# A change to a kernel

A Trainium2 kernel in Tile. Each change is traced through the code before it is run; then its result is given, and at the end why.

## The inputs

From the reference program:

~~~python
D_MODEL = 1024
BATCH = 1
SEQ = 1024
DEPTH = 2
N_MIXERS = 2
N_HGRN_LAYERS = (DEPTH + 1) // 2
N_MLA_LAYERS = DEPTH // 2
RMS_EPS = 1e-6
HGRN_EXPAND = 128
HGRN_HEADS = D_MODEL // HGRN_EXPAND
HGRN_VDIM = D_MODEL // HGRN_HEADS
HGRN_CHUNK = 64
MLA_HEADS = D_MODEL // 128
MLA_NOPE = 128
MLA_ROPE = 64
MLA_QK_HEAD = MLA_NOPE + MLA_ROPE
MLA_V_HEAD = 128
MLA_Q_LORA = D_MODEL // 4
MLA_KV_LORA = D_MODEL // 4
ROPE_THETA = 10000.0
Q_BLOCK = 128
D_FF = 2816
FFN_CONV = 3
kernel_name = "hybrid_hgrn2_mla_convffn_trunk"
_drawn_inputs = setup_inputs
def setup_inputs(seed: int = 0) -> dict:
    key = jax.random.key(seed)
    ks = iter(jax.random.split(key, 32))
    def nrm(shape, scale):
        return jax.random.normal(next(ks), shape, jnp.float32) * scale
    def gain(shape):
        return 1.0 + 0.02 * jax.random.normal(next(ks), shape, jnp.float32)
    D = D_MODEL
    x = jax.random.normal(next(ks), (BATCH, SEQ, D), jnp.float32)
    offsets = jax.random.randint(next(ks), (BATCH, 1), 0, 4096, dtype=jnp.int32)
    positions = offsets + jnp.arange(SEQ, dtype=jnp.int32)[None, :]
    return {
        "x": x,
        "positions": positions,
        "norm_mix": gain((DEPTH, D)),
        "norm_ffn": gain((DEPTH, D)),
        "hgrn_w_in": nrm((N_HGRN_LAYERS, D, 4 * D), D ** -0.5),
        "hgrn_lower_bounds": nrm((N_HGRN_LAYERS, HGRN_HEADS * HGRN_EXPAND), 0.1),
        "hgrn_out_norm": gain((N_HGRN_LAYERS, HGRN_VDIM)),
        "hgrn_w_out": nrm((N_HGRN_LAYERS, D, D), D ** -0.5),
        "mla_w_in": nrm((N_MLA_LAYERS, D, MLA_Q_LORA + MLA_KV_LORA + MLA_ROPE), D ** -0.5),
        "mla_q_a_norm": gain((N_MLA_LAYERS, MLA_Q_LORA)),
        "mla_w_q_up": nrm((N_MLA_LAYERS, MLA_Q_LORA, MLA_HEADS * MLA_QK_HEAD), MLA_Q_LORA ** -0.5),
        "mla_kv_a_norm": gain((N_MLA_LAYERS, MLA_KV_LORA)),
        "mla_w_kv_up": nrm((N_MLA_LAYERS, MLA_KV_LORA, MLA_HEADS * (MLA_NOPE + MLA_V_HEAD)), MLA_KV_LORA ** -0.5),
        "mla_q_norm": gain((N_MLA_LAYERS, MLA_QK_HEAD)),
        "mla_k_norm": gain((N_MLA_LAYERS, MLA_QK_HEAD)),
        "mla_w_out": nrm((N_MLA_LAYERS, MLA_HEADS * MLA_V_HEAD, D), (MLA_HEADS * MLA_V_HEAD) ** -0.5),
        "ffn_w_up": nrm((DEPTH, D, 2 * D_FF), D ** -0.5),
        "ffn_conv_w": nrm((DEPTH, FFN_CONV, 2 * D_FF), FFN_CONV ** -0.5),
        "ffn_conv_b": nrm((DEPTH, 2 * D_FF), 0.01),
        "ffn_w_down": nrm((DEPTH, D_FF, D), D_FF ** -0.5),
    }
def setup_inputs(seed=0):
    import zlib
    import numpy as np
    out = dict(_drawn_inputs(seed))
    spreads = {}
    factors = {'norm_mix': 2.998,
     'norm_ffn': 3.091,
     'hgrn_out_norm': 4.29,
     'mla_q_a_norm': 8.0,
     'mla_kv_a_norm': 8.0,
     'mla_q_norm': 8.0,
     'mla_k_norm': 8.0,
     'ffn_conv_b': 6.061}
    for name, (base, spread) in spreads.items():
        noise = np.random.default_rng([zlib.crc32(name.encode()), seed]).standard_normal(out[name].shape)
        drawn = base * np.exp(spread * noise) if base else spread * noise
        out[name] = __import__('jax').numpy.asarray(drawn.astype(out[name].dtype))
    for name, factor in factors.items():
        out[name] = (out[name] * factor).astype(out[name].dtype)
    return out
~~~

## The kernel

This version passes the check below. Parts that the changes do not touch are left out, as marked.

~~~python
from contextlib import ExitStack
import numpy as np
import concourse.bass as bass
import concourse.tile as tile
from concourse import mybir
from concourse.masks import make_identity
from concourse._compat import with_exitstack
F32 = mybir.dt.float32
F32R = mybir.dt.float32r
BF16 = mybir.dt.bfloat16
I32 = mybir.dt.int32
U8 = mybir.dt.uint8
AF = mybir.ActivationFunctionType
ALU = mybir.AluOpType
AX = mybir.AxisListType
PSUM = bass.MemoryType.PSUM
P = 128
D = 1024
S = 1024
HF = 512
KD = D // P
HEADS = 8
DFF = 2816
NFF = DFF // P
EPS = 1e-6
ROPE = 64
QK = 192
LEVELS = (1, 2, 4, 8, 16, 32)
PC = {}
# ... lines 30 to 34 left out
NPC = _n
NEG = -1e30
MAGIC = 12582912.0
RSQRT_SEED = float(np.float32(6.245059016440429e18))
def _parts(value, bits, n):
    out = []
    rest = np.longdouble(value)
    for _ in range(n):
        e = int(np.floor(np.log2(float(rest))))
        unit = np.longdouble(2.0) ** (e - bits + 1)
        p = np.floor(rest / unit) * unit
        out.append(float(p))
        rest = rest - p
    return out
@with_exitstack
def trunk_kernel(ctx: ExitStack, tc: tile.TileContext, x, pos, par, gout, cst, msk, w_hin, w_hout,
# ... lines 51 to 53 left out
    const = ctx.enter_context(tc.tile_pool(name="const", bufs=1))
    xpool = ctx.enter_context(tc.tile_pool(name="xpool", bufs=1))
    hpool = ctx.enter_context(tc.tile_pool(name="hpool", bufs=1))
    wpool = ctx.enter_context(tc.tile_pool(name="wpool", bufs=3))
    tpool = ctx.enter_context(tc.tile_pool(name="tpool", bufs=2))
    psg = ctx.enter_context(tc.tile_pool(name="psg", bufs=2, space=PSUM))
    def ps_mm():
        return psg.tile([P, HF], F32, tag="mm", name="ps_mm")
    def ps_misc(tag="misc"):
        return psg.tile([P, HF], F32, tag=tag, name="ps_misc", bufs=1 if tag == "misc" else 2)
    def ps_wo():
        return psg.tile([P, HF], F32, tag="wo", name="ps_wo")
    xflat = [xpool.tile([P, KD * HF], F32, tag=f"x{hf}", name=f"x{hf}") for hf in range(2)]
    xt = [t.rearrange("p (k n) -> p k n", k=KD) for t in xflat]
    xs = nc.dram_tensor("x_spill", (2, P, KD, HF), F32).ap()
    acts = nc.dram_tensor("act_spill", (NFF, P, S), F32).ap()
    def fetch_w(src):
        raw = wpool.tile([P, 1024], F32, tag="wraw", name="wraw", bufs=2)
        nc.sync.dma_start(out=raw, in_=src)
        return raw
    prm = const.tile([P, NPC], F32, name="prm")
    nc.sync.dma_start(out=prm, in_=par)
    first = []
    for k in range(0, KD, 2):
        nc.sync.dma_start(out=xt[0][:, k:k + 2, :], in_=x[0][:, k:k + 2, :])
        if k < 4:
            first.append(fetch_w(w_hin[8 - 4 * k]))
    ident = const.tile([P, P], F32, name="ident")
    make_identity(nc, ident)
    ones = const.tile([P, 2], F32, name="ones")
    pool.memset(ones, 1.0)
    ones_r = const.tile([P, P], F32R, name="ones_r")
    pool.memset(ones_r.bitcast(F32), 1.0)
    identb = const.tile([P, P], BF16, name="identb")
    make_identity(nc, identb)
    cmask = const.tile([P, P], BF16, name="cmask")
# ... lines 90 to 92 left out
    fold = const.tile([P, 2, 64], F32, name="fold")
# ... lines 94 to 97 left out
    cs = const.tile([P, 4], F32, name="cs")
    masks = const.tile([P, len(LEVELS), 64], U8, name="masks")
    rope_t = const.tile([P, 2, HF], F32, name="rope_t")
    def pcol(name, i):
        c = PC[name] + i
        return prm[:, c:c + 1]
    def split(src, hi, lo, lo_eng=pool, hi_eng=act):
        if hi_eng is act:
            act.copy(out=hi, in_=src)
        else:
            dve.tensor_copy(out=hi, in_=src)
        lo_eng.tensor_tensor(out=lo, in0=src, in1=hi.bitcast(F32), op=ALU.subtract)
    def load_w(src, tag="w", wp=None, bufs=3, eng=pool):
        lo_eng = dve if first else eng
        raw = first.pop(0) if first else fetch_w(src)
        hi = (wp or wpool).tile([P, 1024], F32R, tag=tag + "hi", name="whi", bufs=bufs)
        lo = (wp or wpool).tile([P, 1024], F32R, tag=tag + "lo", name="wlo", bufs=bufs)
        split(raw, hi, lo, lo_eng=lo_eng)
        return hi, lo
    def v3(ap, a):
        return ap.rearrange("p (a b) -> p a b", a=a)
    def acc3(ps, steps):
        n = len(steps)
        for i, (lh, ll, rh, rl) in enumerate(steps):
            pe.matmul(ps, lhsT=lh, rhs=rh, start=(i == 0), stop=False)
            pe.matmul(ps, lhsT=lh, rhs=rl, start=False, stop=False)
            pe.matmul(ps, lhsT=ll, rhs=rh, start=False, stop=(i == n - 1))
    def rsqrt(v, y, z):
        dve.tensor_scalar(out=y.bitcast(I32), in0=v.bitcast(I32), scalar1=1, scalar2=0x3fffffff,
                          op0=ALU.logical_shift_right, op1=ALU.bitwise_xor)
        dve.tensor_scalar(out=y, in0=y, scalar1=RSQRT_SEED, scalar2=None, op0=ALU.mult)
        for _ in range(3):
            dve.tensor_tensor(out=z, in0=y, in1=y, op=ALU.mult)
            dve.scalar_tensor_tensor(out=z, in0=z, scalar=-0.5, in1=v, op0=ALU.mult, op1=ALU.mult)
            dve.scalar_tensor_tensor(out=y, in0=z, scalar=1.5, in1=y, op0=ALU.add, op1=ALU.mult)
    def token_sums(groups, tag="misc"):
        ps = ps_misc(tag)
        n = 4 * len(groups)
        for gi, sqs in enumerate(groups):
            for t in range(4):
                c = 2 * (4 * gi + t)
                for i, sq in enumerate(sqs):
                    pe.matmul(ps[:, c:c + 2], lhsT=sq[:, t * P:(t + 1) * P], rhs=ones[0:sq.shape[0], 0:2],
                              start=(i == 0), stop=(i == len(sqs) - 1))
        return ps[:, 0:2 * n].rearrange("p (t two) -> p t two", two=2)[:, :, 0]
    def token_rstd(groups, n, extra=None, tag="misc", name="st_y", vname="st_v"):
        sums = token_sums(groups, tag)
        w = 4 * len(groups)
        v = tpool.tile([P, w], F32, tag=vname, name="st_v", bufs=2 if vname == "st_v" else 1)
        y = tpool.tile([P, w], F32, tag=name, name="st_y", bufs=2 if name == "st_y" else 1)
        z = tpool.tile([P, w], F32, tag="st_z", name="st_z")
        if extra is None:
            dve.tensor_scalar(out=v, in0=sums, scalar1=1.0 / n, scalar2=EPS, op0=ALU.mult, op1=ALU.add)
        else:
            dve.scalar_tensor_tensor(out=v, in0=sums, scalar=1.0 / n, in1=extra, op0=ALU.mult, op1=ALU.add)
        rsqrt(v, y, z)
        return (y, v) if vname != "st_v" else y
    def diag(y, lo_eng):
        yh = tpool.tile([P, 4], F32R, tag="yh", name="yh")
        yl = tpool.tile([P, 4], F32, tag="yl", name="yl")
        dve.tensor_copy(out=yh, in_=y)
        dve.tensor_tensor(out=yl, in0=y, in1=yh.bitcast(F32), op=ALU.subtract)
        dg = tpool.tile([P, 2, 4, P], F32R, tag="diag", name="dg", bufs=1)
        for i, (eng, src) in enumerate(((dve, yh.bitcast(F32)), (lo_eng, yl))):
            eng.tensor_tensor(out=dg[:, i], in0=ident[:, None, :].broadcast_to([P, 4, P]),
                              in1=src[:, :, None].broadcast_to([P, 4, P]), op=ALU.mult)
        return dg
    def bcast(y, tag="misc", lo_eng=pool):
        dg = diag(y, lo_eng)
        ps = ps_misc(tag)
        for i in range(2):
            pe.matmul(ps, lhsT=ones_r, rhs=dg[:, i].rearrange("p a b -> p (a b)"), start=(i == 0), stop=(i == 1))
        return ps
    def token_scale(hf):
        acc = tpool.tile([P, HF], F32, tag="acc", name="acc", bufs=1)
        acc2 = tpool.tile([P, 2 * HF], F32, tag="diag", name="acc2", bufs=1)[:, 0:HF]
        act.activation(out=acc2, in_=xt[hf][:, 0, :], func=AF.Square)
        for k in range(1, KD):
            if k == 4:
                act.activation(out=acc, in_=xt[hf][:, k, :], func=AF.Square)
                continue
            sq = tpool.tile([P, HF], F32, tag="sq", name="sq")
            act.activation(out=sq, in_=xt[hf][:, k, :], func=AF.Square)
            if k < 4:
                pool.tensor_tensor(out=acc2, in0=acc2, in1=sq, op=ALU.add)
            else:
                dve.tensor_tensor(out=acc, in0=acc, in1=sq, op=ALU.add)
        dve.tensor_tensor(out=acc, in0=acc, in1=acc2, op=ALU.add)
        return token_rstd([[acc]], D, name=f"y{hf}", vname=f"v{hf}")
    def spread_scale(hf, y, lo_eng=pool):
        rb = tpool.tile([P, HF], F32, tag=f"rb{hf}", name="rb", bufs=1)
        act.copy(out=rb, in_=bcast(y, lo_eng=lo_eng))
        return rb
    def norm_x(hf, which, layer, spread=True, lo_eng=pool):
        hh = hpool.tile([P, KD, HF], F32R, tag=f"hh{hf}", name="hh")
        hl = hpool.tile([P, KD, HF], F32R, tag=f"hl{hf}", name="hl")
        for k in range(KD):
            xk, gain = xt[hf][:, k, :], pcol(which, 8 * layer + k)
            act.activation(out=hh[:, k, :], in_=xk, func=AF.Identity, scale=gain)
            dve.scalar_tensor_tensor(out=hl[:, k, :], in0=xk, scalar=gain, in1=hh[:, k, :].bitcast(F32),
                                     op0=ALU.mult, op1=ALU.subtract)
        y, v = token_scale(hf)
        if not spread:
            return hh, hl, y, v
        return hh, hl, spread_scale(hf, y, lo_eng), y
    KH = KD // 2
    LO, HI = slice(0, KH), slice(KH, KD)
    def normalize(hf, layer):
        nc.sync.dma_start(out=xs[hf], in_=xt[hf])
        rb = spread_scale(hf, token_scale(hf)[0], dve)
        for k in (0, 4, 1, 5, 2, 6, 3, 7):
            xk = xt[hf][:, k, :]
            dve.scalar_tensor_tensor(out=xk, in0=xk, scalar=pcol("ffn", 8 * layer + k), in1=rb,
                                     op0=ALU.mult, op1=ALU.mult)
    def operand(src, wp, tag):
        t = wp.tile([P, 2, KH, HF], F32R, tag=tag, name="bop", bufs=1)
        split(src, t[:, 0], t[:, 1], lo_eng=dve)
        return t
    def first_half(layer):
        normalize(0, layer)
        return [operand(xt[0][:, LO, :], hpool, "hh0"), operand(xt[0][:, HI, :], hpool, "hl0")]
    def second_half(layer, ep):
        normalize(1, layer)
        b11, b12, b21, b22 = xt[0][:, LO, :], xt[1][:, LO, :], xt[0][:, HI, :], xt[1][:, HI, :]
        f2 = ep.tile([P, KH, HF], F32, tag="e2", name="f2")
        def diff(o, a, b):
            dve.tensor_tensor(out=o, in0=a, in1=b, op=ALU.subtract)
        diff(b11, b12, b11)
        diff(f2, b22, b11)
        t2 = operand(f2, hpool, "hh1")
        t1 = operand(b11, hpool, "hl1")
        diff(b12, b22, b12)
        t3 = operand(b12, ep, "e0")
        r22 = operand(b22, ep, "e1")
        diff(b21, b21, f2)
        t4 = operand(b21, ep, "e2")
        return t1, t2, t3, t4, r22
    def add_x(hf, d, ps):
        dve.tensor_tensor(out=xt[hf][:, d, :], in0=xt[hf][:, d, :], in1=ps, op=ALU.add)
    def hgrn(layer, h):
        with ExitStack() as st:
            tp = st.enter_context(tc.tile_pool(name="g_t", bufs=2))
            early = st.enter_context(tc.tile_pool(name="g_e", bufs=2))
            wv = st.enter_context(tc.tile_pool(name="g_wv", bufs=1))
            wop = st.enter_context(tc.tile_pool(name="g_wo", bufs=2))
            ps = st.enter_context(tc.tile_pool(name="g_ps", bufs=1, space=PSUM))
            lbv = pslice = prm[:, PC["lb"]:PC["lb"] + HEADS]
            sm = [wv.tile([P, HEADS], F32, tag=f"lb{i}", name=f"lb{i}") for i in range(5)]
# ... lines 246 to 253 left out
            def weights(hd):
                wf = load_w(w_hin[8 + hd])
                wq = load_w(w_hin[hd])
                vgh = wv.tile([P, KD, 2 * P], F32R, tag="vgh", name="vgh")
                vgl = wv.tile([P, KD, 2 * P], F32R, tag="vgl", name="vgl")
                for i, src in enumerate((w_hin[16 + hd], w_hin[24 + hd])):
                    raw = vg_first.pop(0) if vg_first else fetch_w(src)
                    split(v3(raw, KD), vgh[:, :, i * P:(i + 1) * P], vgl[:, :, i * P:(i + 1) * P],
                          lo_eng=dve if vg_first else pool)
                wts[hd] = wf, wq, vgh, vgl
            def project(hd, hf, bank=ps_mm):
                wf, wq, vgh, vgl = wts[hd]
                hh, hl, rb, y = h[hf]
                def proj(w):
                    p = bank()
                    acc3(p, [(w[0][:, k * P:(k + 1) * P], w[1][:, k * P:(k + 1) * P], hh[:, k, :], hl[:, k, :])
                             for k in range(KD)])
                    return p
                pf = proj(wf)
                Fg = early.tile([P, HF], F32, tag="F", name="Fg")
                K = tp.tile([P, HF], F32, tag="K", name="K")
                dve.tensor_tensor(out=Fg, in0=pf, in1=rb, op=ALU.mult)
                act.activation(out=K, in_=Fg, func=AF.Sigmoid, scale=-1.0)
                act.activation(out=Fg, in_=Fg, func=AF.Sigmoid)
                pool.tensor_scalar(out=Fg, in0=Fg, scalar1=oml[:, hd:hd + 1], scalar2=lb[:, hd:hd + 1],
                                   op0=ALU.mult, op1=ALU.add)
                pool.tensor_scalar(out=K, in0=K, scalar1=oml[:, hd:hd + 1], scalar2=0.0, op0=ALU.mult, op1=ALU.add)
                pq = proj(wq)
                q = early.tile([P, HF], F32, tag="q", name="q", bufs=1)
                Q = tp.tile([P, HF], F32, tag="Q", name="Q")
                dve.tensor_tensor(out=q, in0=pq, in1=rb, op=ALU.mult)
                act.activation(out=Q, in_=q, func=AF.Sigmoid)
                dve.tensor_tensor(out=q, in0=q, in1=Q, op=ALU.mult)
                dve.tensor_tensor(out=Q, in0=q, in1=Fg, op=ALU.mult)
                v = tp.tile([P, 4, P], F32, tag="v", name="v")
                g = tp.tile([P, 4, P], F32, tag="g", name="g", bufs=3)
                for tt in range(2):
                    pv = ps_mm()
                    for t2 in range(2):
                        t = 2 * tt + t2
                        ts_ = slice(t * P, (t + 1) * P)
                        acc3(pv[:, t2 * 256:(t2 + 1) * 256],
                             [(hh[:, k, ts_], hl[:, k, ts_], vgh[:, k, :], vgl[:, k, :]) for k in range(KD)])
                    p3 = v3(pv, 2)
                    for t2 in range(2):
                        t = 2 * tt + t2
                        yt = y[:, t:t + 1]
                        act.activation(out=v[:, t, :], in_=p3[:, t2, 0:P], func=AF.Identity, scale=yt)
                        act.activation(out=g[:, t, :], in_=p3[:, t2, P:2 * P], func=AF.Sigmoid, scale=yt)
                        dve.scalar_tensor_tensor(out=g[:, t, :], in0=p3[:, t2, P:2 * P], scalar=yt, in1=g[:, t, :],
                                                 op0=ALU.mult, op1=ALU.mult)
                pool.tensor_tensor(out=g, in0=g, in1=goutb[:, None, :].broadcast_to([P, 4, P]), op=ALU.mult)
                return Fg, K, q, Q, v, g
            def recur(hd, hf, prj, state):
                Fg, K, q, Q, v, g = prj
                def scores(qq):
                    sc = ps.tile([P, 4, 64], F32, tag="sc", name="sc", bufs=2)
                    for c in range(4):
                        for b in range(2):
                            sl = slice(c * P + b * 64, c * P + b * 64 + 64)
                            pe.matmul(sc[b * 64:b * 64 + 64, c, :], lhsT=K[:, sl], rhs=qq[:, sl], start=True, stop=True)
                    return sc
                SD = tp.tile([P, 4, 64], F32, tag="SD", name="SD", bufs=1)
                dve.tensor_tensor(out=SD, in0=scores(q), in1=fold[:, None, 0:64].broadcast_to([P, 4, 64]), op=ALU.mult)
                def scale(tot, m):
                    nb = HF // (2 * m)
                    tv = tot.rearrange("p (b two) -> p b two", two=2)
                    Qv = Q.rearrange("p (b two m) -> p b two m", two=2, m=m)
                    Kv = K.rearrange("p (b two m) -> p b two m", two=2, m=m)
                    dve.tensor_tensor(out=Qv[:, :, 1, :], in0=Qv[:, :, 1, :],
                                      in1=tv[:, :, 0:1].broadcast_to([P, nb, m]), op=ALU.mult)
                    pool.tensor_tensor(out=Kv[:, :, 0, :], in0=Kv[:, :, 0, :],
                                       in1=tv[:, :, 1:2].broadcast_to([P, nb, m]), op=ALU.mult)
                    nt = tp.tile([P, nb], F32, tag=f"tot{m}", name=f"tot{m}", bufs=2 if m == 64 else 1)
                    dve.tensor_tensor(out=nt, in0=tv[:, :, 0], in1=tv[:, :, 1], op=ALU.mult)
                    return nt
# ... lines 330 to 334 left out
                sc = ps.tile([P, 4, 64], F32, tag="sc", name="sc64", bufs=2)
# ... lines 336 to 338 left out
                ST = tp.tile([P, 4, P], F32, tag="ST", name="ST", bufs=1)
# ... lines 340 to 344 left out
                pT = ps.tile([P, 4, P], F32, tag="sc", name="pT", bufs=2)
# ... lines 346 to 349 left out
                po = ps.tile([P, 4, P], F32, tag="o", name="po")
                ss = tp.tile([P, 4], F32, tag="ss", name="ss")
                junk = tp.tile([P, P], F32, tag="junk", name="junk", bufs=1)
                for c in range(4):
# ... lines 354 to 357 left out
                    if not (hf == 1 and c == 3):
                        pu = ps.tile([P, P], F32, tag="sc", name="pu", bufs=2)
                        pe.matmul(pu, lhsT=kT[:, c, :], rhs=v[:, c, :], start=True, stop=True)
                        ns = tp.tile([P, P], F32, tag=f"state{hd % 2}", name="state")
# ... lines 362 to 369 left out
                y = tp.tile([P, 4], F32, tag="oy", name="oy")
                z = tp.tile([P, 4], F32, tag="oz", name="oz")
# ... lines 372 to 377 left out
            def flip(g):
                pT2 = ps_misc().rearrange("p (a b) -> p a b", a=4)
                for c in range(4):
                    pe.transpose(pT2[:, c, :], g[:, c, :], ident)
                oh = tp.tile([P, HF], F32R, tag="oh", name="oh")
                ol = tp.tile([P, HF], F32R, tag="ol", name="ol")
                split(pT2.rearrange("p a b -> p (a b)"), oh, ol, lo_eng=dve)
                return oh, ol
            def wout(hf, wo, oh, ol):
                for d in range(KD):
                    p = ps_wo()
                    acc3(p, [(wo[0][:, d * P:(d + 1) * P], wo[1][:, d * P:(d + 1) * P], oh, ol)])
                    add_x(hf, d, p)
# ... lines 391 to 393 left out
            for i, tag in enumerate(("hh1", "hl1")):
                raw = hpool.tile([P, 1024], F32, tag=tag, name="vgraw", padded_shape=[P, KD * HF])
# ... lines 396 to 399 left out
            goutb = wv.tile([P, P], F32, tag="goutb", name="goutb")
            nc.sync.dma_start(out=goutb, in_=gout.partition_broadcast(P))
            nc.sync.dma_start(out=cs, in_=cst)
            mstage = tp.tile([P, len(LEVELS), 64], F32, tag="ST", name="mstage", bufs=1)
# ... lines 404 to 408 left out
            for i, (hd, hf) in enumerate(units):
                if hf == 0:
                    wos[hd] = load_w(w_hout[hd], "wo", wop, 2)
                late = [(pend[0], pend[1], *flip(pend[2]))] if i else []
                g, states[hd] = recur(hd, hf, prj, states.get(hd))
                for w in late:
                    wout(*w)
                pend = (hf, wos[hd], g)
                if i + 1 < len(units):
                    if units[i + 1][0] != hd:
                        weights(units[i + 1][0])
                    prj = project(*units[i + 1])
                if i + 2 == len(units):
                    h2 = first_half(layer)
            wout(pend[0], pend[1], *flip(pend[2]))
            return h2
    def rope_table(tp):
# ... lines 426 to 428 left out
        for hf in range(2):
            pi = tp.tile([P, HF], I32, tag="u", name="pi", bufs=1)
            nc.sync.dma_start(out=pi, in_=pos[hf * HF:(hf + 1) * HF].partition_broadcast(P))
            a = tp.tile([P, HF], F32, tag="y0", name="ang", bufs=1)
            kf = tp.tile([P, HF], F32, tag="y1", name="kf", bufs=1)
# ... lines 434 to 445 left out
    def mla(h):
        with ExitStack() as st:
            tp = st.enter_context(tc.tile_pool(name="m_t", bufs=2))
            mp = st.enter_context(tc.tile_pool(name="m_c", bufs=1))
            pp_ = st.enter_context(tc.tile_pool(name="m_p", bufs=3))
            ps = st.enter_context(tc.tile_pool(name="m_ps", bufs=1, space=PSUM))
            krot = tp.tile([P, 2, HF], F32, tag="krot", name="krot", bufs=1)
            ckv = mp.tile([P, 2, 2, S], F32R, tag="ckv", name="ckv")
            krs = mp.tile([P, 2, 4], F32, tag="krs", name="krs")
            vc = mp.tile([P, 2, 4], F32, tag="vc", name="vc")
            rc = mp.tile([P, 2, 4], F32, tag="rc", name="rc")
            vq = mp.tile([P, 2, 4], F32, tag="vq", name="vq")
            def ps_s():
                return ps.tile([P, HF], F32, tag="s", name="sp", bufs=3)
            def cproj(w, hf, bank=ps_mm):
                p = bank()
                hh, hl = h[hf][:2]
                acc3(p, [(w[0][:, k * P:(k + 1) * P], w[1][:, k * P:(k + 1) * P], hh[:, k, :], hl[:, k, :])
                         for k in range(KD)])
                return p
            def clora(w, dst, gname, hf, v, bank=ps_mm):
# ... lines 467 to 471 left out
                for i, p in enumerate(ps_):
# ... lines 473 to 476 left out
                    sq = (tpool.tile([P, HF], F32, tag="sq", name="csq") if dst is not ckv and hf else
                          tpool.tile([P, HF], F32, tag=f"rb{i}", name="csq", bufs=1))
# ... lines 479 to 486 left out
            def ropek(w, hf):
                p = cproj(w, hf)
                y = h[hf][2]
                kr = tpool.tile([P, HF], F32, tag="acc", name="kr", bufs=1)
                dve.scalar_tensor_tensor(out=kr, in0=p, scalar=pcol("kt", 0), in1=rope_t[:, hf, :],
                                         op0=ALU.mult, op1=ALU.mult)
                sq = tpool.tile([P, HF], F32, tag="sq", name="krsq")
# ... lines 494 to 496 left out
                dve.scalar_tensor_tensor(out=k4, in0=token_sums([[sq[0:64, :]]], tag="wo"), scalar=1.0 / QK, in1=k4,
                                         op0=ALU.mult, op1=ALU.mult)
# ... lines 499 to 502 left out
            def rootc(hf):
                y, v4, r4 = h[hf][2], vc[:, hf, :], rc[:, hf, :]
                z = tpool.tile([P, 8], F32, tag="st_z", name="cz")[:, 0:4]
                rsqrt(v4, r4, z)
                dve.tensor_tensor(out=z, in0=v4, in1=r4, op=ALU.mult)
                dve.tensor_tensor(out=z, in0=z, in1=y, op=ALU.mult)
                dve.tensor_tensor(out=krot[:, hf, :], in0=krot[:, hf, :], in1=bcast(z, tag="wo"), op=ALU.mult)
            def cq_tile():
                return hpool.tile([P, 2, 2, S], F32R, tag="hl0", name="cq")
            wts = {}
            def weights(pr):
                wts["q", pr] = [v3(t, 2).rearrange("p k (h c) -> p k h c", h=2) for t in load_w(w_qup[pr])]
                wts["kv", pr] = [v3(t, 2).rearrange("p k (h c) -> p k h c", h=2) for t in load_w(w_kvup[pr])]
            def lora(w, c, hd, c0, hf):
                p = ps_mm()
                sl = slice(hf * HF, (hf + 1) * HF)
                acc3(p, [(w[0][:, k, hd % 2, c0:c0 + P], w[1][:, k, hd % 2, c0:c0 + P], c[:, 0, k, sl], c[:, 1, k, sl])
                         for k in range(2)])
                return p
            def kproj(hd):
                kgs, sqs = [], []
                for hf in range(2):
                    p = lora(wts["kv", hd // 2], ckv, hd, 0, hf)
                    sq = tpool.tile([P, HF], F32, tag="sq", name="ksq")
                    act.activation(out=sq, in_=p, func=AF.Square)
                    kg = tpool.tile([P, HF], F32, tag=f"rb{hf}", name="kg", bufs=1)
                    act.activation(out=kg, in_=p, func=AF.Identity, scale=pcol("kn", 0))
                    kgs.append(kg)
                    sqs.append([sq])
                return kgs, token_rstd(sqs, QK, krs.rearrange("p a b -> p (a b)"), tag="wo")
            def knorm(hd, kgs, y):
                kk = hpool.tile([P, 4, S], F32R, tag=f"hh{hd % 2}", name="kk")
                for hf in range(2):
                    sl = slice(hf * HF, (hf + 1) * HF)
                    rb = bcast(y[:, 4 * hf:4 * hf + 4], tag="wo")
                    kg = kgs[hf]
                    dve.tensor_tensor(out=kg, in0=kg, in1=rb, op=ALU.mult)
                    split(kg, kk[:, 0, sl], kk[:, 1, sl], lo_eng=dve)
                    kt = tpool.tile([P, HF], F32, tag="acc", name="kt", bufs=1)
                    dve.tensor_tensor(out=kt, in0=krot[:, hf, :], in1=rb, op=ALU.mult)
                    split(kt, kk[:, 2, sl], kk[:, 3, sl])
                return kk
            def qproj(hd, hf):
                qq = tp.tile([P, 3, HF], F32R, tag="q", name="qq")
                pn = lora(wts["q", hd // 2], cq, hd, 0, hf)
                pt = lora(wts["q", hd // 2], cq, hd, P, hf)
                sq = tpool.tile([P, HF], F32, tag="sq", name="qsq")
                act.activation(out=sq, in_=pn, func=AF.Square)
                sq2 = tpool.tile([P, HF], F32, tag="sq", name="qsq2")
                act.activation(out=sq2[0:64, :], in_=pt[0:64, :], func=AF.Square)
                pool.tensor_tensor(out=sq[0:64, :], in0=sq[0:64, :], in1=sq2[0:64, :], op=ALU.add)
                y = token_rstd([[sq]], QK, vq[:, hf, :], tag="wo")
                rq = tp.tile([P, 4], F32, tag="rq", name="rq")
                dve.tensor_scalar(out=rq, in0=y, scalar1=float(QK ** -0.5), scalar2=None, op0=ALU.mult)
                act.activation(out=qq[:, 0, :], in_=pn, func=AF.Identity, scale=pcol("qn", 0))
                dve.scalar_tensor_tensor(out=qq[:, 1, :], in0=pn, scalar=pcol("qn", 0),
                                         in1=qq[:, 0, :].bitcast(F32), op0=ALU.mult, op1=ALU.subtract)
                qt = tp.tile([P, 2, HF], F32, tag="qt", name="qt", bufs=1)
                for i in range(2):
                    rows = slice(64 * i, 64 * i + 64)
                    dve.scalar_tensor_tensor(out=qt[0:64, i, :], in0=pt[rows, :], scalar=pcol("qt", 0)[rows],
                                             in1=rope_t[rows, hf, :], op0=ALU.mult, op1=ALU.mult)
                rot = qt[0:64, 0, :]
                pool.tensor_tensor(out=rot, in0=rot, in1=qt[0:64, 1, :], op=ALU.add)
                act.copy(out=qq[0:64, 2, :], in_=rot)
                pool.tensor_tensor(out=qq[64:P, 2, :], in0=rot, in1=qq[0:64, 2, :].bitcast(F32), op=ALU.subtract)
                return qq, rq
            def vproj(pr):
                vv = hpool.tile([P, 8, 2, 256], F32R, tag="hl1", name="vv")
# ... lines 572 to 586 left out
            def attend(hd, b, kk, vv, qq, rq, oh, ol):
                pts = []
                for j in (2 * b, 2 * b + 1):
# ... lines 590 to 593 left out
                    mx = tp.tile([P, 2], F32, tag="mx", name="mx")
# ... lines 595 to 607 left out
                    nb = tp.tile([P, 1], F32, tag="nb", name="nb")
# ... lines 609 to 612 left out
                    pp = pp_.tile([P, S], F32, tag="p", name="pp")
                    sm = tp.tile([P, 2], F32, tag="sm", name="sm")
# ... lines 615 to 624 left out
                for i in range(b + 1):
# ... lines 626 to 631 left out
                    th = tp.tile([P, 4 * P], F32R, tag="pth", name="th")
                    tl = tp.tile([P, 4 * P], F32R, tag="ptl", name="tl")
# ... lines 634 to 646 left out
                split(po, oh[:, sl], ol[:, sl], lo_eng=dve)
            def wout(hf, wo, o):
                for d in range(KD):
                    p = ps_mm()
                    acc3(p, [(wo[0][:, d * P:(d + 1) * P], wo[1][:, d * P:(d + 1) * P], o[0], o[1])])
                    add_x(hf, d, p)
            def otile():
                return (tp.tile([P, HF], F32R, tag="oh", name="oh"), tp.tile([P, HF], F32R, tag="ol", name="ol"))
# ... lines 655 to 658 left out
            wq.append([pp_.tile([P, S], F32R, tag="p", name="wcq") for _ in range(2)])
# ... lines 660 to 677 left out
            for hd in range(HEADS):
                more = hd + 1 < HEADS
                if more and hd % 2 == 1:
                    weights((hd + 1) // 2)
                o0 = otile()
                attend(hd, 0, kk, vv, *q0, *o0)
                if late:
                    wout(*late)
                wo = load_w(w_mout[hd], "wo", tp, 1)
                if more:
                    kp = kproj(hd + 1)
                attend(hd, 1, kk, vv, *q0, *o0)
                if more:
                    q0 = qproj(hd + 1, 0)
                o1 = otile()
                attend(hd, 2, kk, vv, *q1, *o1)
                wout(0, wo, o0)
                if more:
                    kk2 = knorm(hd + 1, *kp)
                attend(hd, 3, kk, vv, *q1, *o1)
                if not more:
                    h2 = first_half(1)
                late = (1, wo, o1)
                if more:
                    kk = kk2
                    q1 = qproj(hd + 1, 1)
                    if hd % 2 == 1:
                        vv = vproj((hd + 1) // 2)
            wout(*late)
            return h2
    def ffn(layer, h):
        with ExitStack() as st:
            wfp = st.enter_context(tc.tile_pool(name="f_w", bufs=1))
            fps = st.enter_context(tc.tile_pool(name="f_ps", bufs=3, space=PSUM))
            def ps_up():
                return fps.tile([P, HF], F32, tag="up", name="ps_up")
            up_phase(layer, h, wfp, ps_up)
            return down_phase(layer, wfp, ps_up)
    def up_phase(layer, h, wfp, ps_up):
        with ExitStack() as st:
            ep = st.enter_context(tc.tile_pool(name="f_e", bufs=1))
            b11, b21 = h
            us, ys = [[t[:, i * S:(i + 1) * S] for i in range(4)] for t in xflat]
            def combos(j):
                g = fetch_w(w_up[layer][j])
                u = fetch_w(w_up[layer][NFF + j])
                a11, a12, a21, a22 = g[:, 0:HF], g[:, HF:S], u[:, 0:HF], u[:, HF:S]
                def pair(tag="wc", wp=wfp, bufs=3):
                    return [wp.tile([P, S], F32R, tag=tag + x, name="w" + x, bufs=bufs) for x in ("hi", "lo")]
                t1 = pair("w", wpool, 3)
                split(g, *t1, lo_eng=dve)
                t4 = [x[:, 0:HF] for x in pair("w", wpool, 3)]
                split(a22, *t4, lo_eng=dve)
                for o, p, q, op in ((a22, a21, a22, ALU.add), (a21, a11, a21, ALU.subtract),
                                    (a11, a22, a11, ALU.subtract), (a12, a12, a11, ALU.subtract)):
                    dve.tensor_tensor(out=o, in0=p, in1=q, op=op)
                t2 = pair()
                split(g, *t2, lo_eng=dve)
                t3 = pair()
                split(u, *t3, lo_eng=dve)
                def half(t, i):
                    return [x[:, i * HF:(i + 1) * HF] for x in t]
                return dict(a11=half(t1, 0), a12=half(t1, 1), s2=half(t2, 0), s4=half(t2, 1), s3=half(t3, 0),
                            s1=half(t3, 1), a22=t4)
            def product(p, a, b, first=True):
                for k in range(KH):
                    ks = slice(k * P, (k + 1) * P)
                    for n, (l, r) in enumerate(((0, 0), (0, 1), (1, 0))):
                        pe.matmul(p, lhsT=a[l][:, ks], rhs=b[:, r, k, :], start=first and k == 0 and n == 0,
                                  stop=k == KH - 1 and n == 2, skip_group_check=not first)
            def cw(i, ff):
                return pcol("cw", (layer * 3 + i) * 44 + ff)
            def conv(ff, u, y):
                act.activation(out=y, in_=u, func=AF.Identity, scale=cw(2, ff),
                               bias=pcol("cb", layer * 44 + ff))
                for i in (1, 2):
                    dve.scalar_tensor_tensor(out=y[:, i:S], in0=u[:, 0:S - i], scalar=cw(2 - i, ff), in1=y[:, i:S],
                                             op0=ALU.mult, op1=ALU.add)
            def add(dst, p):
                dve.tensor_tensor(out=dst, in0=dst, in1=p, op=ALU.add)
            L, R = slice(0, HF), slice(HF, S)
            ts = {}
            def start(j):
                c = combos(j)
                ug, uu = us[2 * (j % 2)], us[2 * (j % 2) + 1]
                c.update(ug=ug, uu=uu, yb=ps_mm(), wb=ps_wo())
                product(c["yb"], c["a11"], b11)
                product(c["wb"], c["a12"], b21)
                return c
            def opened(c):
                act.copy(out=c["ug"][:, L], in_=c["yb"])
                add(c["ug"][:, L], c["wb"])
            def tail(j, c):
                product(c["zb"], c["a22"], t4, False)
                add(c["uu"][:, L], c["zb"])
                y = ys[2 * (j % 2) + 1]
                conv(NFF + j, c["uu"], y)
                yg = c["yg"]
                dve.tensor_tensor(out=yg, in0=yg, in1=y, op=ALU.mult)
                nc.sync.dma_start(out=acts[j], in_=yg)
            def middle(j, c, prev):
                product(c["yb"], c["s2"], t2, False)
                act.copy(out=c["uu"][:, L], in_=c["yb"])
                if prev is not None:
                    tail(j - 1, prev)
                product(c["yb"], c["s1"], t1, False)
                act.copy(out=c["uu"][:, R], in_=c["yb"])
                c["zb"] = ps_up()
                product(c["zb"], c["s3"], t3)
                add(c["uu"][:, R], c["zb"])
                product(c["yb"], c["s4"], r22, False)
                act.copy(out=c["ug"][:, R], in_=c["yb"])
                yg = ys[2 * (j % 2)]
                conv(j, c["ug"], yg)
                act.activation(out=yg, in_=yg, func=AF.Silu)
                c["yg"] = yg
            c0, c1 = start(0), start(1)
            t1, t2, t3, t4, r22 = second_half(layer, ep)
            opened(c0)
            opened(c1)
            middle(0, c0, None)
            middle(1, c1, c0)
            prev = c1
            for j in range(2, NFF):
                c = start(j)
                opened(c)
                middle(j, c, prev)
                prev = c
            tail(NFF - 1, prev)
    def down_phase(layer, wfp, ps_up):
        with ExitStack() as st:
            tp = st.enter_context(tc.tile_pool(name="f_t", bufs=1))
            ring = None
            h2 = []
            for hf in range(2):
                nc.sync.dma_start(out=xt[hf], in_=xs[hf])
            for hf in range(2):
                ring = hpool.tile([P, 2, KH, HF], F32R, tag=f"hl{hf}", name="ring")
                acc = [ps_mm(), ps_mm(), ps_wo(), ps_wo(), ps_up(), ps_up(), ps_up()]
                if hf == 1 and layer == 0:
                    h2.append(norm_x(0, "mix", 1, spread=False))
                acc.append(ps_misc())
                late = 3 if hf == 1 and layer == 0 else 0
                held = []
                def mm(j, d, w, a):
                    for n, (l, r) in enumerate(((0, 0), (0, 1), (1, 0))):
                        pe.matmul(acc[d], lhsT=w[l][:, d * P:(d + 1) * P], rhs=a[:, r], start=j == 0 and n == 0,
                                  stop=j == NFF - 1 and n == 2)
                for j in range(NFF):
                    w = load_w(w_down[layer][j], eng=dve)
                    raw = tpool.tile([P, HF], F32, tag=f"rb{j % 2}", name="araw", bufs=1)
                    nc.sync.dma_start(out=raw, in_=acts[j][:, hf * HF:(hf + 1) * HF])
                    a = ring[:, :, j % KH, :]
                    split(raw, a[:, 0], a[:, 1], lo_eng=dve)
                    held.append((j, KD - 1, w, a))
                    for d in range(KD - 1):
                        mm(j, d, w, a)
                    if j >= late:
                        while held:
                            mm(*held.pop(0))
                    if layer == 0 and hf == 0 and j == 1:
                        rope_table(tp)
                for d in range(KD):
                    add_x(hf, d, acc[d])
                    if layer == 1 and d % 2 == 1:
                        nc.sync.dma_start(out=out[hf][:, d - 1:d + 1, :], in_=xt[hf][:, d - 1:d + 1, :])
            if layer == 0:
                h2.append(lambda: norm_x(1, "mix", 1, spread=False))
            return h2
# ... lines 847 to 851 left out
def host_arrays(inp):
# ... lines 853 to 857 left out
    def cols(a):
        return np.asarray(a).reshape(-1, P).T
    qn = np.asarray(inp["mla_q_norm"])[0]
    kn = np.asarray(inp["mla_k_norm"])[0]
    def tail(g):
        a, b = g[P:P + 32], g[P + 32:P + 64]
        return np.concatenate([a, b, b, a])[:, None]
# ... lines 865 to 872 left out
    cst[:, 0] = np.tile(inv, 4)
# ... lines 874 to 880 left out
    def ktiles(w):
        w = np.asarray(w)
        k, n = w.shape
        return np.ascontiguousarray(w.reshape(k // P, P, n // P, P).transpose(2, 1, 0, 3)).reshape(n // P, P, k)
# ... lines 885 to 888 left out
    arr["w_min"] = ktiles(np.concatenate([wi[:, :512], r1, r2, r2, r1], axis=1))
    def up2(w, parts):
        w = np.asarray(w)[0].reshape(2, P, 4, 2, -1)
        w = np.concatenate([w[..., a:b] for a, b in parts], axis=-1)
        return np.ascontiguousarray(w.transpose(2, 1, 0, 3, 4)).reshape(4, P, 1024)
# ... lines 894 to 897 left out
    arr["w_up"] = np.stack([ktiles(wu[l]) for l in range(2)])
    arr["w_down"] = np.ascontiguousarray(np.asarray(inp["ffn_w_down"]).reshape(2, NFF, P, D))
    return arr
def kernel(**inputs):
# ... lines 902 to 905 left out
    for name, a in host_arrays(inputs).items():
        arrays[f"in_{name}_dram"] = a
        args[name] = nc.dram_tensor(f"in_{name}_dram", a.shape, mybir.dt.from_np(a.dtype), kind="ExternalInput").ap()
    args["out"] = nc.dram_tensor("out_0_dram", (2, P, KD, HF), F32, kind="ExternalOutput").ap()
# ... lines 910 to 915 left out
~~~

## The check

Each version is built for the chip and then run in the instruction-level simulator with its race detector on. The run must end, and the outputs must be finite and agree with the reference within bounds. A version can fail by a data race, a semaphore race, a deadlock, NaN or inf, wrong values, a read of memory that it has not written, or a refusal by the build. The simulator fills memory that was never written with NaN and refuses most reads of bytes that still belong to an earlier tile. Tile gives a tile its slot at its first write; tiles of one tag take their slots in the order in which the code first writes them, while other ready work may be reordered; a deadlock over slots is found when the kernel is built. The race detector takes semaphore waits and drains, with what follows from them, as order. Queue order serves between TensorE's matmuls and transposes, except in the row-tile case below; on another engine it does not order a compute instruction's write after an earlier compute instruction's read, whatever the distance. It also counts as data races, when nothing orders them, two engines on one PSUM bank and 32-partition quadrant, reads included; two matmuls from different row tiles of one tiling mode into one bank and quadrant; and two Pool instructions in which different Q7 cores both read or both write the same 16 partitions, the cores being counted from each operand's start partition. A wait on an engine's compute instruction covers its earlier compute instructions. Most reads of SBUF or PSUM bytes last written under another tensor's name are refused, padding included.

## Change 1, to the kernel above

~~~diff
--- before.py
+++ after.py
@@ -67,6 +67,7 @@
     xt = [t.rearrange("p (k n) -> p k n", k=KD) for t in xflat]
     xs = nc.dram_tensor("x_spill", (2, P, KD, HF), F32).ap()
     acts = nc.dram_tensor("act_spill", (NFF, P, S), F32).ap()
+    opening = nc.dram_tensor("open_spill", (NFF, P, S), F32).ap()
     def fetch_w(src):
         raw = wpool.tile([P, 1024], F32, tag="wraw", name="wraw", bufs=2)
         nc.sync.dma_start(out=raw, in_=src)
@@ -202,6 +203,28 @@
         return hh, hl, spread_scale(hf, y, lo_eng), y
     KH = KD // 2
     LO, HI = slice(0, KH), slice(KH, KD)
+    OPENED = tuple(range(1, 17, 2))
+    L, R = slice(0, HF), slice(HF, S)
+    def halves(t):
+        return [[x[:, i * HF:(i + 1) * HF] for x in t] for i in range(2)]
+    def product(p, a, b, first=True):
+        for k in range(KH):
+            ks = slice(k * P, (k + 1) * P)
+            for n, (l, r) in enumerate(((0, 0), (0, 1), (1, 0))):
+                pe.matmul(p, lhsT=a[l][:, ks], rhs=b[:, r, k, :], start=first and k == 0 and n == 0,
+                          stop=k == KH - 1 and n == 2, skip_group_check=not first)
+    def open_strips(layer, h):
+        b11, b21 = h
+        parts = hpool.tile([P, 4, S], F32, tag="hh1", name="parts")
+        for j in OPENED:
+            a11, a12 = halves(load_w(w_up[layer][j], eng=dve))
+            p = ps_mm()
+            t = parts[:, j // 2 % 4, :]
+            product(p, a11, b11)
+            act.copy(out=t[:, R], in_=p)
+            product(p, a12, b21, False)
+            act.copy(out=t[:, L], in_=p)
+            nc.sync.dma_start(out=opening[j], in_=t)
     def normalize(hf, layer):
         nc.sync.dma_start(out=xs[hf], in_=xt[hf])
         rb = spread_scale(hf, token_scale(hf)[0], dve)
@@ -224,11 +247,11 @@
             dve.tensor_tensor(out=o, in0=a, in1=b, op=ALU.subtract)
         diff(b11, b12, b11)
         diff(f2, b22, b11)
-        t2 = operand(f2, hpool, "hh1")
-        t1 = operand(b11, hpool, "hl1")
+        t2 = operand(f2, ep, "e0")
+        t1 = operand(b11, ep, "e1")
         diff(b12, b22, b12)
-        t3 = operand(b12, ep, "e0")
-        r22 = operand(b22, ep, "e1")
+        t3 = operand(b12, hpool, "hl1")
+        r22 = operand(b22, hpool, "hh1")
         diff(b21, b21, f2)
         t4 = operand(b21, ep, "e2")
         return t1, t2, t3, t4, r22
@@ -418,7 +441,7 @@
                     if units[i + 1][0] != hd:
                         weights(units[i + 1][0])
                     prj = project(*units[i + 1])
-                if i + 2 == len(units):
+                if i + 1 == len(units):
                     h2 = first_half(layer)
             wout(pend[0], pend[1], *flip(pend[2]))
             return h2
@@ -690,8 +713,11 @@
                 if more:
                     q0 = qproj(hd + 1, 0)
                 o1 = otile()
+                if not more:
+                    wout(0, wo, o0)
                 attend(hd, 2, kk, vv, *q1, *o1)
-                wout(0, wo, o0)
+                if more:
+                    wout(0, wo, o0)
                 if more:
                     kk2 = knorm(hd + 1, *kp)
                 attend(hd, 3, kk, vv, *q1, *o1)
@@ -718,14 +744,17 @@
             ep = st.enter_context(tc.tile_pool(name="f_e", bufs=1))
             b11, b21 = h
             us, ys = [[t[:, i * S:(i + 1) * S] for i in range(4)] for t in xflat]
-            def combos(j):
+            def combos(j, opened):
                 g = fetch_w(w_up[layer][j])
                 u = fetch_w(w_up[layer][NFF + j])
                 a11, a12, a21, a22 = g[:, 0:HF], g[:, HF:S], u[:, 0:HF], u[:, HF:S]
                 def pair(tag="wc", wp=wfp, bufs=3):
                     return [wp.tile([P, S], F32R, tag=tag + x, name="w" + x, bufs=bufs) for x in ("hi", "lo")]
-                t1 = pair("w", wpool, 3)
-                split(g, *t1, lo_eng=dve)
+                c = {}
+                if not opened:
+                    t1 = pair("w", wpool, 3)
+                    split(g, *t1, lo_eng=dve)
+                    c["a11"], c["a12"] = halves(t1)
                 t4 = [x[:, 0:HF] for x in pair("w", wpool, 3)]
                 split(a22, *t4, lo_eng=dve)
                 for o, p, q, op in ((a22, a21, a22, ALU.add), (a21, a11, a21, ALU.subtract),
@@ -735,16 +764,9 @@
                 split(g, *t2, lo_eng=dve)
                 t3 = pair()
                 split(u, *t3, lo_eng=dve)
-                def half(t, i):
-                    return [x[:, i * HF:(i + 1) * HF] for x in t]
-                return dict(a11=half(t1, 0), a12=half(t1, 1), s2=half(t2, 0), s4=half(t2, 1), s3=half(t3, 0),
-                            s1=half(t3, 1), a22=t4)
-            def product(p, a, b, first=True):
-                for k in range(KH):
-                    ks = slice(k * P, (k + 1) * P)
-                    for n, (l, r) in enumerate(((0, 0), (0, 1), (1, 0))):
-                        pe.matmul(p, lhsT=a[l][:, ks], rhs=b[:, r, k, :], start=first and k == 0 and n == 0,
-                                  stop=k == KH - 1 and n == 2, skip_group_check=not first)
+                (c["s2"], c["s4"]), (c["s3"], c["s1"]) = halves(t2), halves(t3)
+                c["a22"] = t4
+                return c
             def cw(i, ff):
                 return pcol("cw", (layer * 3 + i) * 44 + ff)
             def conv(ff, u, y):
@@ -755,19 +777,44 @@
                                              op0=ALU.mult, op1=ALU.add)
             def add(dst, p):
                 dve.tensor_tensor(out=dst, in0=dst, in1=p, op=ALU.add)
-            L, R = slice(0, HF), slice(HF, S)
-            ts = {}
-            def start(j):
-                c = combos(j)
+            def strip(j, prev):
+                opened = j in OPENED
+                c = combos(j, opened)
+                c["j"] = j
                 ug, uu = us[2 * (j % 2)], us[2 * (j % 2) + 1]
-                c.update(ug=ug, uu=uu, yb=ps_mm(), wb=ps_wo())
-                product(c["yb"], c["a11"], b11)
-                product(c["wb"], c["a12"], b21)
+                c["uu"] = uu
+                yb = ps_mm()
+                if opened:
+                    nc.sync.dma_start(out=ug, in_=opening[j])
+                else:
+                    product(yb, c["a11"], b11)
+                    act.copy(out=ug[:, L], in_=yb)
+                    wb = ps_wo()
+                    product(wb, c["a12"], b21)
+                    add(ug[:, L], wb)
+                def read(dst):
+                    if opened:
+                        dve.tensor_tensor(out=dst, in0=ug[:, R], in1=yb, op=ALU.add)
+                    else:
+                        act.copy(out=dst, in_=yb)
+                product(yb, c["s2"], t2, opened)
+                read(uu[:, L])
+                if prev is not None:
+                    tail(prev)
+                product(yb, c["s1"], t1, False)
+                read(uu[:, R])
+                c["zb"] = ps_up()
+                product(c["zb"], c["s3"], t3)
+                add(uu[:, R], c["zb"])
+                product(yb, c["s4"], r22, False)
+                read(ug[:, R])
+                yg = ys[2 * (j % 2)]
+                conv(j, ug, yg)
+                act.activation(out=yg, in_=yg, func=AF.Silu)
+                c["yg"] = yg
                 return c
-            def opened(c):
-                act.copy(out=c["ug"][:, L], in_=c["yb"])
-                add(c["ug"][:, L], c["wb"])
-            def tail(j, c):
+            def tail(c):
+                j = c["j"]
                 product(c["zb"], c["a22"], t4, False)
                 add(c["uu"][:, L], c["zb"])
                 y = ys[2 * (j % 2) + 1]
@@ -775,35 +822,12 @@
                 yg = c["yg"]
                 dve.tensor_tensor(out=yg, in0=yg, in1=y, op=ALU.mult)
                 nc.sync.dma_start(out=acts[j], in_=yg)
-            def middle(j, c, prev):
-                product(c["yb"], c["s2"], t2, False)
-                act.copy(out=c["uu"][:, L], in_=c["yb"])
-                if prev is not None:
-                    tail(j - 1, prev)
-                product(c["yb"], c["s1"], t1, False)
-                act.copy(out=c["uu"][:, R], in_=c["yb"])
-                c["zb"] = ps_up()
-                product(c["zb"], c["s3"], t3)
-                add(c["uu"][:, R], c["zb"])
-                product(c["yb"], c["s4"], r22, False)
-                act.copy(out=c["ug"][:, R], in_=c["yb"])
-                yg = ys[2 * (j % 2)]
-                conv(j, c["ug"], yg)
-                act.activation(out=yg, in_=yg, func=AF.Silu)
-                c["yg"] = yg
-            c0, c1 = start(0), start(1)
             t1, t2, t3, t4, r22 = second_half(layer, ep)
-            opened(c0)
-            opened(c1)
-            middle(0, c0, None)
-            middle(1, c1, c0)
-            prev = c1
-            for j in range(2, NFF):
-                c = start(j)
-                opened(c)
-                middle(j, c, prev)
-                prev = c
-            tail(NFF - 1, prev)
+            open_strips(layer, h)
+            prev = None
+            for j in range(NFF):
+                prev = strip(j, prev)
+            tail(prev)
     def down_phase(layer, wfp, ps_up):
         with ExitStack() as st:
             tp = st.enter_context(tc.tile_pool(name="f_t", bufs=1))
~~~

### Trace

1. Hunks in order.
 - A DRAM tensor `opening` of (22, 128, 1024) F32.
 - `OPENED` = 1, 3, ..., 15, with `halves`, `product`, `L` and `R` moved outward. New `open_strips` uses tags `whi`/`wlo` (load_w), `mm`, and hpool tag `hh1` for `parts` [128, 4, 1024] F32.
 - `second_half`: t2 and t1 go to ep `e0`/`e1`; t3 goes to hpool `hl1` and r22 to hpool `hh1`.
 - `hgrn`: `first_half` moves from `i + 2` to `i + 1`.
 - `mla`: for the last head, `wout(0, ...)` moves ahead of `attend(hd, 2, ...)`.
 - `up_phase`: `combos` skips t1 for opened strips; `start`/`opened`/`middle` merge into `strip`; `tail` takes the strip number from `c["j"]`. The new order is `second_half`, `open_strips`, then 22 strips.

2. `opening`: who writes what is read? Strips read `opening[j]` only for j in `OPENED`, and `open_strips` writes exactly those eight, both halves of each: `act.copy(out=t[:, R], in_=p)` and `act.copy(out=t[:, L], in_=p)`. Row indices reach 15, below 22. No unwritten DRAM row is read.

3. Values of an opened strip. `product(p, a11, b11)` starts a group and R receives a11·b11. `product(p, a12, b21, False)` then adds, so L receives the full a11·b11 + a12·b21. The old code formed the same L as yb + wb. In `strip`, `product(yb, c["s2"], t2, opened)` starts a fresh bank for opened strips, and `read` adds `ug[:, R]`, which restores the a11·b11 term. For an unopened strip, yb already holds a11·b11, so `first=False` is right. The later groups s1 and s4 add without a start flag, as before. The last read writes `ug[:, R]` in place from itself, element for element, with only one PSUM input. The arithmetic agrees.

4. Shapes of the moved operands. `operand` makes [128, 2, 4, 512] F32R, 4096 words or 16 KiB, and `parts` is 4 × 1024 = 4096 words, also 16 KiB. The `hh1` and `hl1` tags already held [128, 8, 512] tiles of 4096 words. In ep, `e0`, `e1` and `e2` keep their old largest sizes: `f2` is 8 KiB and the `e2` operand 16 KiB. SBUF use by these tags does not grow.

5. `hgrn`: can the later `first_half` see a wrong xt[0]? At `i + 1 == len(units)` every `late` wout has been written in code, and only `wout(pend[0], ...)` for the last unit remains. The old place left the last two units' wouts to come after `normalize(0)`, so an x0 update among them would have broken the passing version. The new place leaves a subset of those. The `units` line is left out, but this holds whatever its order. The step closes on that subset.

6. `mla`: the early `wout(0, wo, o0)` reads o0, which both `attend(hd, 0, ...)` and `attend(hd, 1, ...)` have filled, and `wo`, loaded earlier in the same iteration. It remains ahead of `first_half(1)`. The second wout of that head still uses `wo` afterwards. Parts of `attend` are left out, but the dependence through `oh`/`ol` is by named tile. Nothing fails here.

7. `second_half`: is anything overwritten early? `f2` takes `e2`, is read by t2's split and by `diff(b21, b21, f2)`, and only then does `operand(b21, ep, "e2")` take the slot. b11 of xt[0] is read by `operand(b11, ep, "e1")` and not needed later. At the moment t3 and r22 want `hl1` and `hh1`, the earlier tiles there are those of the finished mixer, such as hh/hl for half 1, or kk and vv. Their readers lie earlier in the code, so both get their slots.

8. Tag `hh1` next. The pool is `tc.tile_pool(name="hpool", bufs=1)`, so the tag has one slot, and neither `r22 = operand(b22, hpool, "hh1")` nor the `parts` call raises it. In `up_phase` the code order is
 `t1, t2, t3, t4, r22 = second_half(layer, ep)`, then `open_strips(layer, h)`, then `prev = strip(j, prev)` for j = 0..21.
 r22 is first written inside `second_half` by `split`. `parts` is first written inside `open_strips`, at j = 1, by `act.copy(out=t[:, R], in_=p)`. First writes of a tag follow code order, so `parts` gets the slot only once r22 is released. Release needs every accessor of r22, the last being `product(yb, c["s4"], r22, False)` in strip 21.

9. Could those readers of r22 run before `parts` is written, since ready work may be reordered? Take the PSUM tag `mm`, two slots in `psg`. `open_strips` asks for one `ps_mm` tile per opened strip, eight in all.
 - j = 1 takes slot one: `product(p, a11, b11)` can run, but `act.copy(out=t[:, R], in_=p)` needs `parts`. The second product into p follows that copy, because it overwrites what the copy reads.
 - j = 3 takes slot two and stops at its own copy.
 - j = 5 needs a third slot, which frees only when j = 1's or j = 3's copies have read p.
 - Strip 0's `yb = ps_mm()` is the ninth of this run of the tag, written first after all eight. It gets no slot.
 Hence strip 0 cannot begin its yb products, and its r22 product cannot run.

10. A second link closes the same loop. Strip 1 does `nc.sync.dma_start(out=ug, in_=opening[1])`, and its `read(uu[:, L])` adds `ug[:, R]`. That DMA needs the store of `opening[1]`, which reads `parts`. Strip 1's r22 product in turn accumulates into the yb that this read must have taken first. So even with more `mm` slots, r22 could not be finished before `parts` exists.

11. The cycle, stated once: `parts` waits for the release of r22; the release waits for strips 0 to 21; strip 0 waits for an `mm` slot; that slot waits for the copy into `parts`. No schedule avoids it, since first writes of `hh1` and of `mm` keep code order. It arises in layer 0 already, and `ffn` for layer 1 would repeat it.

12. The remaining places, briefly. `load_w(..., eng=dve)` in `open_strips` uses the existing `whi`/`wlo` tags with three slots; each opened strip drops its t1, so those tags carry no extra standing tile. `parts[:, j // 2 % 4, :]` runs 0, 1, 2, 3, 0, 1, 2, 3, so the second round rewrites each part after its own DMA store, a tracked dependence. `act.copy` and the `tensor_tensor` with one PSUM input are legal. Nothing found there comes earlier than step 11.

13. Weighing: arithmetic, shapes and operand rules all close. The sharing of the single `hh1` slot between r22, live to the last strip, and `parts`, first written after r22 but needed before the strips, is certain on every schedule and would be met while slots are assigned at build. The forecast is a deadlock over slots.

Verdict before the run: it deadlocks (chance of passing: 3 in 100).

### Result

The version deadlocked.

~~~text
DeadlockException: Deadlock detected!
Tile whi_7011 (needed by I-7013, InstTensorCopy from kernel.py::107) is waiting for a slot of tag 'whi' (without tag= or offset=, a tile's tag is its name) of pool 'wpool' (bufs=3); all of that tag's slots are held by whi_6909, whi_6943, whi_6977.
Tile wraw_7077 (needed by I-7078, InstDMACopy from kernel.py::73) is waiting for a slot of tag 'wraw' (without tag= or offset=, a tile's tag is its name) of pool 'wpool' (bufs=2); all of that tag's slots are held by wraw_7009, wraw_7043.
Tile ps_mm_6981 (needed by I-6982, InstMatmult from kernel.py::214) is waiting for a slot of tag 'mm' of pool 'psg' (bufs=2); all of that tag's slots are held by ps_mm_6913, ps_mm_6947.
Tile parts_6906 (needed by I-6926, InstTensorCopy from kernel.py::224) is waiting for a slot of tag 'hh1' of pool 'hpool' (bufs=1); all of that tag's slots are held by bop_6899.
If the tiles on a line above must be live at the same time, raise bufs= for their tag or give some of them another tag.
  line 934, in kernel: with tile.TileContext(nc, schedule_with_timeline_sim=True) as tc:
~~~

## Trying a fix

Steps 8, 9 and 11 found this: `parts_6906` waits on `bop_6899`, which is r22. `ps_mm_6981` (strip 5) waits on strips 1 and 3; `whi_7011` and `wraw_7077` queue behind. The added order is at fault; `parts` must take and release `hh1` before r22.

~~~diff
--- before.py
+++ after.py
@@ -823,6 +823,6 @@
                 dve.tensor_tensor(out=yg, in0=yg, in1=y, op=ALU.mult)
                 nc.sync.dma_start(out=acts[j], in_=yg)
+            open_strips(layer, h)
             t1, t2, t3, t4, r22 = second_half(layer, ep)
-            open_strips(layer, h)
             prev = None
             for j in range(NFF):
~~~

`open_strips` reads only `b11`, `b21` and weights, so `parts` needs just the mixer's release of `hh1`. Its eight stores then release it to r22 before strip 0, and the `mm` slots drain. No tile or byte is added. The remaining risk is a fault hidden until now: strips 0 to 2 write `whi` five times in three slots, but each wait there is met by an earlier strip or its tail. A pass is likely. Chance of passing: 88 in 100.

The patched version passed the check.

The run confirms that putting `open_strips` before `second_half` breaks the cycle; the patched version was not run on a chip. It cures the fault, undoes no hunk and adds no tile. The first write of r22 now waits for the last of the eight stores. A second `hh1` slot would need 16 KiB per partition more, and the printed tiles leave SBUF no such room; it was not tried.

## Why change 1 failed

A slot passes to the next tile of its tag only after every access to the tile that holds it, and the tiles follow the code's order of first writes. The check's text gives that order; release after the last access is how Tile works, as step 8 states. Before the change `hh1` went to t2 and nothing later in `up_phase` asked for that tag, so its long life blocked nothing.

On a chip. The build stops while the instructions are being ordered, so no program exists and nothing reaches a chip.

The trace in hindsight. Step 8 decided it, with steps 9 and 11 closing the cycle. Step 12's "those tags carry no extra standing tile" is not contradicted by the message: the `whi` slots stay held only as a consequence of the stuck copies, and the patched version keeps the same `load_w` calls and passes. Step 6 rested partly on left-out lines of `attend`, and step 5 argued without the left-out `units` line; the patched version leaves both moves in place and passes, which bears them out for this check.

To carry over. When a change puts a tile on a tag, find the earlier tile whose slot it must take and every access to that tile, and check whether any of them waits, through data or another tag's slots, on the new tile's first write.
